# A change to a kernel

A Trainium2 kernel in Tile. Each change is traced through the code before it is run; then its result is given, and at the end why.

## The inputs

From the reference program:

~~~python
D_MODEL = 1024
BATCH = 1
SEQ = 256
DEPTH = 1
CONV_DIM = D_MODEL
CONV_KERNEL = 31
SSM_EXPAND = 2
SSM_DIM = SSM_EXPAND * D_MODEL
SSM_HEAD_DIM = 64
SSM_HEADS = SSM_DIM // SSM_HEAD_DIM
SSM_GROUPS = 4
SSM_STATE = 128
SSM_CONV = 4
SSM_CHUNK = 128
SSM_BC = 2 * SSM_GROUPS * SSM_STATE
FFN_DIM = 2816
FFN_CONV = 3
DN_ALPHA = (2 * DEPTH) ** 0.25
DN_BETA = (8 * DEPTH) ** -0.25
LN_EPS = 1e-5
RMS_EPS = 1e-5
IN_SIZES = (2 * CONV_DIM, SSM_DIM, SSM_DIM + SSM_BC, SSM_HEADS, D_MODEL, D_MODEL)
IN_DIM = sum(IN_SIZES)
MOBA_HEADS = 8
MOBA_HEAD_DIM = 64
MOBA_BLOCK = 256
MOBA_TOPK = 3
MOBA_Q_CHUNK = 64
DIFF_HEADS = 4
DIFF_HEAD_DIM = 64
ATTN_Q_BLOCK = 128
ROPE_THETA = 10000.0
N_GROUPS = 4
EXPERTS_PER_GROUP = 8
N_EXPERTS = N_GROUPS * EXPERTS_PER_GROUP
EXPERT_TOPK = 2
D_EXPERT = 512
NORM_EPS = 1e-6
NEG_INF = -1e30
MOBA_WIDTH = MOBA_HEADS * MOBA_HEAD_DIM
DIFF_QK_WIDTH = DIFF_HEADS * 2 * DIFF_HEAD_DIM
DIFF_V_WIDTH = DIFF_HEADS * 2 * DIFF_HEAD_DIM
def setup_inputs(seed=0):
    out = dict(first_inputs(seed))
    for name, value in second_inputs(seed + 1).items():
        if name != "x":
            out[name + "_2"] = value
    return out
def setup_inputs(seed=0):
    import zlib
    import numpy as np
    out = dict(_drawn_inputs(seed))
    spreads = {}
    factors = {'conv_dw_b': 6.866,
     'conv_ln_g': 5.606,
     'conv_ln_b': 8.0,
     'ssm_conv_b': 8.0,
     'ssm_d': 8.0,
     'ssm_norm_w': 3.841,
     'ffn_dw_b': 6.535,
     'b_ada_2': 2.769,
     'norm1_g_2': 8.0,
     'lambda_q1_2': 6.506,
     'lambda_k1_2': 5.391,
     'lambda_k2_2': 5.193,
     'diff_subln_g_2': 8.0,
     'norm2_g_2': 4.307,
     'b_group_2': 6.414,
     'b_expert_2': 8.0,
     'final_g_2': 2.947}
    for name, (base, spread) in spreads.items():
        noise = np.random.default_rng([zlib.crc32(name.encode()), seed]).standard_normal(out[name].shape)
        drawn = base * np.exp(spread * noise) if base else spread * noise
        out[name] = jnp.asarray(drawn.astype(out[name].dtype))
    for name, factor in factors.items():
        out[name] = (out[name] * factor).astype(out[name].dtype)
    return out
~~~

## The kernel

This version passes the check below. Parts that the changes do not touch are left out, as marked.

~~~python
import math
from contextlib import ExitStack
import numpy as np
import concourse.bass as bass
import concourse.tile as tile
from concourse import mybir
from concourse._compat import with_exitstack
from concourse.masks import make_identity
F32 = mybir.dt.float32
F32R = mybir.dt.float32r
BF16 = mybir.dt.bfloat16
U32 = mybir.dt.uint32
I32 = mybir.dt.int32
AF = mybir.ActivationFunctionType
ALU = mybir.AluOpType
AX = mybir.AxisListType
PSUM = bass.MemoryType.PSUM
P = 128
T = 256
D = 1024
KD = 8
NH = 32
NE = 32
CAP = 64
UNIT = 2048
HALF = 1024
HL = 4
RING, RINGX, RINGA, RINGC, RINGB = 5, 5, 3, 4, 5
FFN = 2816
CK = 31
LN_EPS = 1e-5
RMS_EPS = 1e-5
NORM_EPS = 1e-6
ALPHA = 2.0 ** 0.25
LAM_INIT = 0.8 - 0.6 * math.exp(-0.3 * 0)
NEG = -1e30
def _units():
    u = []
    def chan(name, src, col, n, kt=8):
        step = min(n, UNIT // kt)
        for j in range(n // step):
            u.append((f"{name}{j}", src, 0, kt, col + step * j, step))
    def tok(name, src, col, kt):
        for k in range(0, kt, 4):
            u.append((f"{name}_{k // 4}", src, k, min(4, kt - k), col, 512))
    for j in range(4):
        chan(f"glu{j}a", "w_in", 256 * j, 256)
        chan(f"glu{j}g", "w_in", 1024 + 256 * j, 256)
    xb = 4096
    for g in range(4):
        u.append((f"bc{g}", "w_in", 0, 8, (xb + 2048 + 128 * g, xb + 2560 + 128 * g), 256))
        chan(f"xs{g}", "w_in", xb + 512 * g, 512)
        tok(f"z{g}", "w_in", 2048 + 512 * g, 8)
    chan("ga", "w_in", 7200, 1024)
# ... lines 55 to 64 left out
    for n in range(2):
        tok(f"dn{n}", "w_ffn_down", 512 * n, 22)
    for i, s in enumerate(("qm", "km", "vm", "qd", "kd", "vd")):
        tok(s, "w_in_2", 512 * i, 8)
    chan("gm", "w_in_2", 3072, 1024)
    chan("gd", "w_in_2", 4096, 1024)
    chan("pm", "w_proj_moba_2", 0, 1024, 4)
    chan("pd", "w_proj_diff_2", 0, 1024, 4)
    for n in range(2):
        tok(f"wu{n}", "w_out_2", 512 * n, 8)
    return u
UNITS = _units()
OFFSET = {}
# ... lines 78 to 81 left out
PP = [
# ... lines 83 to 87 left out
PPO = {}
for _l in (PP, PP2):
    _o = 0
    for _n, _w in _l:
        PPO[_n] = (_l is PP2, _o)
        _o += _w
NPP, NPP2 = (sum(w for _, w in l) for l in (PP, PP2))
RS = [
# ... lines 96 to 98 left out
RSO = {}
# ... lines 100 to 103 left out
NRS = _o
ROWS = ["ln_in_g", "ln_in_b", "ln1_g", "ln1_b", "ln2_g", "ln2_b", "final_g_2"]
def _unit(w, k0, kt, c, n):
    w = w[k0 * P:(k0 + kt) * P]
    w = np.concatenate([w[:, s:s + n // 2] for s in c], axis=1) if isinstance(c, tuple) else w[:, c:c + n]
    return w.reshape(kt, P, n).transpose(1, 0, 2).reshape(-1)
def layout(inp):
    a = {k: np.asarray(v) for k, v in inp.items()}
    sq = {k: (v[0] if k not in ("ln_in_g", "ln_in_b", "final_g_2") else v) for k, v in a.items()}
    out = {"x": sq["x"]}
    out["stream"] = np.concatenate([_unit(sq[s], k0, kt, c, n) for _, s, k0, kt, c, n in UNITS])
    w = sq["w_in"][:, 7168:7200]
    out["w_dt"] = np.ascontiguousarray(w.reshape(8, P, 32).transpose(1, 0, 2))
    r = np.concatenate([sq["w_group_2"], sq["w_expert_2"]], axis=1)
    out["w_route"] = np.ascontiguousarray(r.reshape(8, P, 36).transpose(1, 0, 2))
    ex = np.empty((NE, 3, 2, P, UNIT), np.float32)
    for i, n in enumerate(("w_gate_2", "w_up_2")):
        ex[:, i] = sq[n].reshape(NE, 2, 4, P, 512).transpose(0, 1, 3, 2, 4).reshape(NE, 2, P, UNIT)
    ex[:, 2] = sq["w_down_2"].reshape(NE, 4, P, 2, 512).transpose(0, 3, 2, 1, 4).reshape(NE, 2, P, UNIT)
    out["experts"] = ex.reshape(-1)
    for key, group in (("pp", PP), ("pp2", PP2)):
        cols = []
        for n, width in group:
            v = sq[n]
            if n in ("conv_dw_w", "ssm_conv_w", "ffn_dw_w"):
                v = v.reshape(v.shape[0], -1, P).transpose(2, 1, 0).reshape(P, width)
            else:
                v = v.reshape(width, P).T
            cols.append(v)
        out[key] = np.ascontiguousarray(np.concatenate(cols, axis=1))
    out["rs"] = np.concatenate([sq[n].reshape(-1) for n, _ in RS])[None]
    out["rows"] = np.stack([sq[n].reshape(-1) for n in ROWS])
    inv = (1.0 / (np.float32(10000.0) ** (np.arange(0, 64, 2, dtype=np.float32) / np.float32(64)))).astype(np.float32)
    ang = np.arange(T, dtype=np.float32)[:, None] * inv[None, :]
    c, s = np.cos(ang).astype(np.float32), np.sin(ang).astype(np.float32)
    out["rope"] = np.concatenate([c, c, -s, s], axis=1)
    return out
class Act:
    def __init__(self, f=None, h=None, l=None):
        self.f, self.h, self.l = f, h, l
class Halves:
    def __init__(self, *parts):
        self.parts = parts
    def __getitem__(self, i):
        p, k, *r = i
        return self.parts[k // 4][(p, k % 4, *r)]
@with_exitstack
def block_kernel(ctx, tc, I, out, modes):
    nc = tc.nc
    V, S, G, PE = nc.vector, nc.scalar, nc.gpsimd, nc.tensor
    const = ctx.enter_context(tc.tile_pool(name="const", bufs=1, reuse_waits="tile"))
    ring = ctx.enter_context(tc.tile_pool(name="ring", bufs=RING, reuse_waits="tile"))
    tmp = ctx.enter_context(tc.tile_pool(name="tmp", bufs=2, reuse_waits="tile"))
    mm = ctx.enter_context(tc.tile_pool(name="mm", bufs=4, space=PSUM))
    sm = ctx.enter_context(tc.tile_pool(name="sm", bufs=2, space=PSUM))
    ss = ctx.enter_context(tc.tile_pool(name="ss", bufs=2, space=PSUM))
    ehl = ctx.enter_context(ExitStack())
    hl = ehl.enter_context(tc.tile_pool(name="hl", bufs=HL, reuse_waits="tile"))
    dense = ctx.enter_context(ExitStack())
    dcon = dense.enter_context(tc.tile_pool(name="dcon", bufs=1, reuse_waits="tile"))
    def bank(pool, name):
        return pool.tile([P, 512], F32, tag="b", name=name)
    def stream(name):
        if name in ready:
            return ready[name][0], name
        off, kt, n = OFFSET[name]
        w = ring.tile([P, UNIT], F32, tag="w", name=f"w_{name}")
        src = I["stream"][off:off + P * kt * n].rearrange("(p m) -> p m", p=P)
        nc.sync.dma_start(w[:, :kt * n], src)
        return w[:, :kt * n].rearrange("p (k n) -> p k n", k=kt), name
    pp = dcon.tile([P, NPP], F32, name="pp")
    rs = dcon.tile([P, NRS], F32, name="rs")
    pp2 = const.tile([P, NPP2], F32, name="pp2")
    res = const.tile([P, 2, D], F32, name="res")
    ident = const.tile([P, P], F32, name="ident")
    make_identity(nc, ident)
    neghalf = const.tile([P, 16], F32, name="neghalf")
    V.memset(neghalf, -0.5)
    def par(name, i=0, n=1):
        second, o = PPO[name]
        return (pp2 if second else pp)[:, o + i:o + i + n]
    def row(name, pool):
        r = pool.tile([P, D], F32, tag="row", name=f"r_{name}", bufs=2)
        i = ROWS.index(name)
        nc.sync.dma_start(r, I["rows"][i:i + 1, :].to_broadcast([P, D]))
        return r
    def rsqrt(out, in_, scale, eps):
        n = out.free_size()
        first = V.tensor_scalar(out, in_, scale, eps, op0=ALU.mult, op1=ALU.add).ins
        e = neghalf[:, :n]
        if len(out.shape) == 3:
            e = e.rearrange("p (a b) -> p a b", a=out.shape[1])
        G.tensor_tensor(out, out, e, op=ALU.pow)
        return first
    def mode_of(name):
        return modes.get(name, 3)
    sg_pool = dense.enter_context(tc.tile_pool(name="sg", bufs=2, reuse_waits="tile"))
    ada_pool = sg_pool
    def split(h, l, f):
        a = S.activation(h, f, AF.Copy)
        return a.ins, V.tensor_tensor(l, f, h.bitcast(F32), op=ALU.subtract).ins
    def split_act(a, kt, step=4):
        for k in range(0, kt, step):
            s = slice(k, min(kt, k + step))
            split(a.h[:, s], a.l[:, s], a.f[:, s])
    def act(pool, kt, name, tags=("ah", "al"), f=None):
        return Act(f, *(pool.tile([P, kt, T], F32R, tag=t, name=f"{name}_{t}") for t in tags))
    def passes(w, name):
# ... lines 212 to 223 left out
        for i, (ks, cs) in enumerate(cuts):
            h, l = (hl.tile([P, HALF], F32R, tag=t, name=f"{t}_{name}_{i}")[:, :len(ks) * len(cs)]
# ... lines 226 to 229 left out
    def order(cuts, c0, n):
        return [(k, part, w[:, k - ks[0], c0 - cs[0]:c0 - cs[0] + n]) for ks, cs, ps_ in cuts if c0 in cs
                for some in (ps_[:2], ps_[2:]) for k in ks for part, w in some]
    def keep_warm(n, pool, name):
        b = bank(pool, f"warm_{name}")
        for _ in range(n):
            PE.matmul(b[:, :P], ident, ident, start=True, stop=True)
    ready = {}
    def prepare(name):
        w, _ = stream(name)
        ready[name] = (w, passes(w, name))
# ... lines 241 to 257 left out
        def part(u, t, kt, ps_):
            m = order(ps_, 0, 512)
            for j, (k, p_, wp) in enumerate(m):
                PE.matmul(banks[t], getattr(x, p_)[:, u + k, t * P:(t + 1) * P], wp,
                          start=(u == 0 and j == 0), stop=(u + kt == ktot and j == len(m) - 1))
# ... lines 263 to 273 left out
    def units(name, n):
        return [f"{name}{j}" for j in range(n)]
    def to_chan(src, evac, name, kt=8):
        for k in range(0, kt, 2):
            b = bank(sm, f"tr_{name}_{k}").rearrange("p (c t) -> p c t", c=2)
            for c in range(2):
                for t in range(2):
                    PE.transpose(b[:, c, t * P:(t + 1) * P], src(t, k + c), ident)
            evac(k, b)
    def affine_split(a, scale, bias, name):
        def evac(k, ps_):
            f = a.f[:, k:k + 2] if a.f is not None else sg_pool.tile([P, 2, T], F32, tag="sg", name=f"f_{name}{k}")
            for c in range(2):
                if k % 4:
                    a.last = V.tensor_scalar(f[:, c, :], ps_[:, c, :], scale(k + c), bias(k + c), op0=ALU.mult, op1=ALU.add).ins
                else:
                    a.act = S.activation(f[:, c, :], ps_[:, c, :], AF.Identity, scale=scale(k + c), bias=bias(k + c)).ins
            if a.f is None:
                a.act, a.last = split(a.h[:, k:k + 2], a.l[:, k:k + 2], f)
        return evac
    rstd = []
    def mean_rstd(x, name, eps=LN_EPS):
        st = tmp.tile([P, 2, 6], F32, tag="bnst", name=f"st_{name}")
        for h in range(2):
            V.bn_stats(st[:, h, :], x[:, h * 512:(h + 1) * 512])
        mv = tmp.tile([P, 2], F32, tag="mv", name=f"mv_{name}")
        V.bn_aggr(mv, st)
        r = tmp.tile([P, 1], F32, tag="rst", name=f"rs_{name}", bufs=4)
        rstd.append(rsqrt(r, mv[:, 1:2], 1.0, eps))
        return mv[:, 0:1], r
    def norm_rows(xn, src, t, name, kind, eps=LN_EPS):
        x = src[:, t, :]
        if kind == "ln":
            mean, r = mean_rstd(x, f"{name}{t}", eps)
            if t == 0 and name in ("in", "ln1"):
                nm = tmp.tile([P, 1], F32, tag="nm", name=f"nm_{name}{t}")
# ... lines 310 to 312 left out
        r = tmp.tile([P, 1], F32, tag="rst", name=f"rs_{name}{t}", bufs=4)
        s2 = tmp.tile([P, 1], F32, tag="s2", name=f"s2_{name}{t}")
# ... lines 315 to 319 left out
    def affine_rows(dst, src, g, b, eng):
        for t in range(2):
            eng.tensor_tensor(dst[:, t, :], src[:, t, :], g, op=ALU.mult)
            eng.tensor_tensor(dst[:, t, :], dst[:, t, :], b, op=ALU.add)
    def chan4(x, t, k, name):
        b = bank(sm, f"tr_{name}_{t}{k}").rearrange("p (c t) -> p c t", c=4)
        for c in range(4):
            last = PE.transpose(b[:, c, :], x[:, t, (k + c) * P:(k + c + 1) * P], ident).ins
        return b, last
    def to_chan_split(x, a, scale, bias, name, banks, after):
        for t in range(2):
            tok = slice(t * P, (t + 1) * P)
# ... lines 332 to 341 left out
    def scale_bias(dst, src, scale, bias):
        S.activation(dst, src, AF.Identity, scale=scale, bias=bias)
    cpad = dcon.tile([P, 8, 32], F32, name="cpad")
    V.memset(cpad, 0.0)
    silu_c = const.tile([P, 8], F32, name="silu_c")
    lam = const.tile([P, 4], F32, name="lam")
    mod = const.tile([P, 48], F32, name="mod")
    def load_ada(n, w):
        for i, v in enumerate(w):
            off = OFFSET[f"ada{n}_{i}"][0]
            nc.sync.dma_start(v, I["stream"][off:off + P * UNIT].rearrange("(p m) -> p m", p=P))
            ready[f"ada{n}_{i}"] = (v.rearrange("p (k n) -> p k n", k=4), None)
    pending = []
    def step(n=1):
        for _ in range(n):
            pending.pop(0)()
    def total(n, a):
        b = bank(sm, f"sum_ada{n}")
        for c in range(4):
            PE.matmul(b[:, c:c + 1], a[:, c * P:(c + 1) * P], ones[:, 0:1], start=True, stop=True)
        V.tensor_tensor(mod[:, 4 * n:4 * n + 4], b[:, :4], par("b_ada_2", 4 * n, 4), op=ALU.add)
    def ada(n, pool=mm):
        ps_ = bank(pool, f"ps_ada{n}")
        for i in range(2):
            w, _ = stream(f"ada{n}_{i}")
            for q in range(4):
                PE.matmul(ps_[32 * q:32 * q + 32, :], cpad[:, 4 * i + q, :], w[:, q, :], start=(i == 0), stop=(i == 1))
        got = []
        def evac():
            got.append(ada_pool.tile([P, 512], F32, tag="ada", name=f"sb_ada{n}", bufs=1))
            S.activation(got[0], ps_, AF.Copy)
        pending.append(evac)
        pending.append(lambda: total(n, got[0]))
    def ada_v(n):
        a = ada_pool.tile([P, 512], F32, tag="adv", name=f"sb_ada{n}", bufs=1)
        for i in range(2):
            w, _ = stream(f"ada{n}_{i}")
            for q in range(4):
                c = silu_c[:, 4 * i + q:4 * i + q + 1]
                if i + q:
                    V.scalar_tensor_tensor(a, w[:, q, :], c, a, op0=ALU.mult, op1=ALU.add)
                else:
                    V.tensor_scalar(a, w[:, q, :], c, None, op0=ALU.mult)
        return lambda: total(n, a)
    def mod_rows(col, pool, name):
        got = []
        for h in range(2):
            b = bank(pool, f"mr_{name}{h}")
            for c in range(4):
                PE.matmul(b[:, c * P:(c + 1) * P], col[:, 4 * h + c:4 * h + c + 1].to_broadcast([P, P]), ident,
                          start=True, stop=True)
            got.append(b)
        return got
    fetched, rings = [], {"ring": ring}
    slots_ = ["ringx"] * RINGX + ["ringa"] * RINGA + ["ringc"] * RINGC + ["ring"] * RING + ["ringb"] * RINGB
    def prefetch(n):
        while n > 0 and len(fetched) < 6 * NE:
            n -= 1
            c = len(fetched)
            e, i = 2 * (c // 12) + c % 2, (c % 12) // 2
            which = slots_.pop(next(j for j, r in enumerate(slots_) if c < 6 * NE - 12 or r != "ring"))
            slots_.append(which)
            w = rings[which].tile([P, UNIT], F32, tag="w", name=f"we_{e}_{i}")
            off = (6 * e + i) * P * UNIT
            src = I["experts"][off:off + P * UNIT].rearrange("(p m) -> p m", p=P)
            step_ = UNIT // 4 if e == NE - 1 and i > 2 else UNIT
            for j in range(0, UNIT, step_):
                nc.sync.dma_start(w[:, j:j + step_], src[:, j:j + step_])
            fetched.append(w.rearrange("p (k n) -> p k n", k=4))
    erw = ctx.enter_context(ExitStack())
    with ExitStack() as e1:
        b1 = e1.enter_context(tc.tile_pool(name="b1", bufs=1, reuse_waits="tile"))
        hT = act(b1, 8, "hT")
        vpad = b1.tile([P, 8, T + CK - 1], F32, tag="vpad", name="vpad")
        cacc = b1.tile([P, 8, T], F32, tag="cacc", name="cacc")
        ynT = Act(b1.tile([P, 16, T], F32, tag="ynT", name="ynT"))
        gate = {n: b1.tile([P, 8, T], F32, name=f"gate_{n}") for n in ("ga", "gb")}
        acs = b1.tile([P, T], BF16, name="acs")
        nacs = b1.tile([P, 2, 32], F32, name="nacs")
        dt = b1.tile([P, 2, 32], F32, name="dt")
        a_ = b1.tile([P, 2, 32], F32, name="a_")
        dec = b1.tile([P, 2, 32], F32, name="dec")
        with tc.tile_pool(name="pre", bufs=1, reuse_waits="tile") as pre:
            w_dt = pre.tile([P, 8, 32], F32, name="w_dt")
            x_sb = pre.tile([P, 2, D], F32, name="x_sb")
# ... lines 427 to 429 left out
            xn0 = pre.tile([P, 2, D], F32, name="xn0")
            hT.f = pre.tile([P, 8, T], F32, name="hTf")
# ... lines 432 to 438 left out
            with tc.issue_after(hT.last), tc.issue_after(hT.act):
                ident_b = dcon.tile([P, P], BF16, name="ident_b")
                V.tensor_copy(ident_b, ident)
                ones = dcon.tile([P, P], F32, name="ones")
                V.memset(ones, 1.0)
                upper = dcon.tile([P, P], F32, name="upper")
                G.affine_select(out=upper, in_=ones, pattern=[[1, P]], compare_op=ALU.is_ge, fill=0.0, base=0, channel_multiplier=-1)
                strict = dcon.tile([P, P], F32, name="strict")
                G.affine_select(out=strict, in_=ones, pattern=[[-1, P]], compare_op=ALU.is_gt, fill=0.0, base=0, channel_multiplier=1)
                before_b = const.tile([P, P], BF16, name="before_b")
                V.tensor_tensor(before_b, upper, ident, op=ALU.subtract)
                pick = dcon.tile([P, 32], BF16, name="pick")
                V.tensor_tensor(pick, ident[:, 0:32], ident[:, 32:64], op=ALU.add)
                V.tensor_tensor(pick, pick, ident[:, 64:96], op=ALU.add)
                ones_b = const.tile([P, P], BF16, name="ones_b")
                V.memset(ones_b, 1.0)
                strict_b = dcon.tile([P, P], BF16, name="strict_b")
                V.tensor_scalar(strict_b, strict, NEG, None, op0=ALU.mult)
                slots = const.tile([P, CAP], F32, name="slots")
# ... lines 458 to 462 left out
            for j in range(4):
                pa, pg = gemm_chan([f"glu{j}a0", f"glu{j}g0"], hT)
                sg = sg_pool.tile([P, 2, T], F32, tag="sg", name=f"sg{j}")
# ... lines 466 to 472 left out
            wd = [pre.tile([P, 8, 32], F32R, name=f"w_dt_{i}") for i in "hl"]
# ... lines 474 to 478 left out
            dtT = pre.tile([32, T], F32, name="dtT")
# ... lines 480 to 483 left out
            def s32(name):
                return pre.tile([P, 2, 32], F32, name=name)
# ... lines 486 to 500 left out
            lt = pre.tile([P, 64], F32, name="lt")
# ... lines 502 to 509 left out
            ah = pre.tile([P, 32], F32, name="ah")
# ... lines 511 to 513 left out
            a3 = pre.tile([P, 2, 3, 32], F32, name="a3")
# ... lines 515 to 518 left out
            rest = pre.tile([P, T], F32, name="rest")
# ... lines 520 to 527 left out
        def tap(i, k):
            o = cacc[:, i, :]
            if k == 0:
                V.tensor_scalar(o, vpad[:, i, 0:T], par("conv_dw_w", i * CK), par("conv_dw_b", i), op0=ALU.mult, op1=ALU.add)
            else:
                V.scalar_tensor_tensor(o, vpad[:, i, k:k + T], par("conv_dw_w", i * CK + k), o, op0=ALU.mult, op1=ALU.add)
        def conv4(dst, ps_, c):
            S.activation(dst, ps_, AF.Identity, scale=par("ssm_conv_w", 4 * c + 3), bias=par("ssm_conv_b", c))
            for s in range(1, 4):
                V.scalar_tensor_tensor(dst[:, s:], ps_[:, :T - s], par("ssm_conv_w", 4 * c + 3 - s), dst[:, s:],
                                       op0=ALU.mult, op1=ALU.add)
        ssd = {}
        with tc.tile_pool(name="grp", bufs=1, reuse_waits="tile") as grp:
            def ssd_in(g):
                (pbc,) = gemm_chan([f"bc{g}"], hT)
                bcT = grp.tile([P, 2, T], F32, tag="bcT", name=f"bcT{g}", bufs=2)
# ... lines 544 to 546 left out
                xsT = grp.tile([P, 4, T], F32, tag="xsT", name=f"xsT{g}")
# ... lines 548 to 551 left out
                zs = grp.tile([P, 2, 512], F32, tag="zs", name=f"zs{g}", bufs=2)
# ... lines 553 to 555 left out
            def ssd_core(g):
                bcT, xsT, zs = ssd.pop(g)
                h8 = slice(8 * g, 8 * g + 8)
                xh = grp.tile([P, 2, 512], F32, tag="xh", name=f"xh{g}")
                xd = grp.tile([P, 2, 512], F32, tag="xd", name=f"xd{g}")
# ... lines 561 to 572 left out
                b0 = grp.tile([P, P], F32, tag="b0", name=f"b0{g}")
                S.activation(b0, pb[:, :P], AF.Copy)
                xw = grp.tile([P, 512], F32, tag="xw", name=f"xw{g}")
# ... lines 576 to 579 left out
                st = grp.tile([P, 512], F32, tag="st", name=f"st{g}")
                S.activation(st, pst, AF.Copy)
                yg = grp.tile([P, 2, 512], F32, tag="yg", name=f"yg{g}")
                for c in range(2):
# ... lines 584 to 586 left out
                    cb = grp.tile([P, P], F32, tag="cb", name=f"cb{g}{c}", bufs=2)
                    S.activation(cb, pcb[:, :P], AF.Copy)
                    ems = []
                    for q in range(2):
                        psg = bank(ss, f"sg{g}{c}{q}").rearrange("p (h l) -> p h l", h=4)
                        em = grp.tile([P, 4, P], F32, tag="em", name=f"em{g}{c}{q}", bufs=2)
# ... lines 593 to 607 left out
                    yo = grp.tile([P, 512], F32, tag="xw", name=f"yo{g}{c}")
# ... lines 609 to 615 left out
                    s2 = grp.tile([P, 1], F32, tag="gs2", name=f"gs2{g}{c}", bufs=2)
                    S.activation(yo, y, AF.Square, accum_out=s2)
                    r = grp.tile([P, 1], F32, tag="gr", name=f"gr{g}{c}", bufs=2)
                    rsqrt(r, s2, 1.0 / 512, RMS_EPS)
                    S.activation(y, y, AF.Copy, scale=r)
                def evac(k, ps_):
                    for i in range(2):
                        S.activation(ynT.f[:, 4 * g + k + i, :], ps_[:, i, :], AF.Copy, scale=par("ssm_norm_w", 4 * g + k + i))
# ... lines 624 to 640 left out
        rw = erw.enter_context(tc.tile_pool(name="rw", bufs=1, reuse_waits="tile", side="right"))
        late = e1.enter_context(tc.tile_pool(name="late", bufs=1, reuse_waits="tile"))
        ynT.h, ynT.l = (late.tile([P, 16, T], F32R, tag=f"ynT_{i}", name=f"ynT_{i}") for i in "hl")
        split_act(ynT, 16)
        def ssm_out(j):
            (ps_,) = gemm_chan([f"ws{2 * j}", f"ws{2 * j + 1}"], ynT)
            gt = gate["gb"][:, 2 * j:2 * j + 2, :]
            V.scalar_tensor_tensor(gt, gt, 1.0, ps_, op0=ALU.add, op1=ALU.mult)
# ... lines 649 to 654 left out
        def pair_sums(x, name):
            s_ = sg_pool.tile([P, 2, T], F32, tag="sg", name=f"pair_{name}")
            V.tensor_tensor(s_, x[:, 0:2, :], x[:, 2:4, :], op=ALU.add)
            for i in (4, 6):
                V.tensor_tensor(s_, s_, x[:, i:i + 2, :], op=ALU.add)
            return s_
# ... lines 661 to 675 left out
        crs = late.tile([P, 2], F32, name="crs")
# ... lines 677 to 689 left out
        for n, i in ((4, "h"), (5, "l")):
            w = late.tile([P, 2, UNIT], F32, tag=f"ynT_{i}", name=f"w_ada{n}")
            load_ada(n, (w[:, 0], w[:, 1]))
        rg, rb = row("ln1_g", rw), row("ln1_b", rw)
        mixhl = b1.tile([P, 16, T], F32R, tag="ynT", name="mixhl")
# ... lines 695 to 710 left out
    with ExitStack() as e2:
        b2 = e2.enter_context(tc.tile_pool(name="b2", bufs=1, reuse_waits="tile"))
        xn1 = b2.tile([P, 2, D], F32, tag="xn1", name="xn1")
        first, last = (norm_rows(xn1, res, t, "ln1", "ln", 4 * LN_EPS) for t in range(2))
# ... lines 715 to 721 left out
        w_ada = [b2.tile([P, UNIT], F32, name=f"w_ada{i}") for i in range(3)]
        class Last:
            def __getitem__(self, i):
                return cv[0][i[0], i[1] - 20, i[2]]
        guT.f = Last()
        for j in range(11):
# ... lines 728 to 731 left out
            if j == 2:
# ... lines 733 to 736 left out
                load_ada(7, (w_ada[2], b2.tile([P, UNIT], F32, tag="xn1", name="w_ada3")))
            cv = []
            for b, ps_ in enumerate(banks):
                o = b2.tile([P, 2, T], F32, tag=f"cv{b}", name=f"cv{b}_{j}", bufs=2)
# ... lines 741 to 750 left out
        load_ada(8, [b2.tile([P, UNIT], F32, tag=i, name=f"w_ada8{i}") for i in ("ah", "al")])
# ... lines 752 to 760 left out
        xr = ring.tile([P, UNIT], F32, tag="w", name="xr").rearrange("p (t c) -> p t c", t=2)
# ... lines 762 to 774 left out
    with ExitStack() as e3:
        dense.close()
        b3o = e3.enter_context(tc.tile_pool(name="b3o", bufs=1, reuse_waits="tile"))
        sg_pool = e3.enter_context(tc.tile_pool(name="sg2", bufs=2, reuse_waits="tile"))
        ec = e3.enter_context(ExitStack())
        dcon = ec.enter_context(tc.tile_pool(name="dcon2", bufs=1, reuse_waits="tile"))
        ada_pool = dcon
        ident_b = dcon.tile([P, P], BF16, name="ident_b2")
        ones = dcon.tile([P, P], F32, name="ones2")
        mask_b = dcon.tile([P, P], BF16, name="mask_b")
        rs = dcon.tile([P, 36], F32, name="rs2")
        w_rt = dcon.tile([P, 8, 36], F32, name="w_rt")
        rope = dcon.tile([P, 2, 128], F32, name="rope")
        eo = e3.enter_context(ExitStack())
        b3 = eo.enter_context(tc.tile_pool(name="b3", bufs=1, reuse_waits="tile"))
        eu = eo.enter_context(ExitStack())
        b3u = eu.enter_context(tc.tile_pool(name="b3u", bufs=1, reuse_waits="tile"))
        uT = act(b3u, 8, "uT", f=b3.tile([P, 8, T], F32, tag="gate_gm", name="uTf"))
        nc.sync.dma_start(rope, I["rope"].rearrange("(t p) c -> p t c", p=P))
        ob = RSO["b_group_2"]
# ... lines 795 to 803 left out
        rings["ringx"] = ctx.enter_context(tc.tile_pool(name="ringx", bufs=RINGX, reuse_waits="tile", side="right"))
        gate2 = {n: b3.tile([P, 8, T], F32, tag=f"gate_{n}", name=f"gate_{n}") for n in ("gm", "gd")}
        att = eu.enter_context(tc.tile_pool(name="att", bufs=1, reuse_waits="tile"))
        erot = eu.enter_context(ExitStack())
        rot = erot.enter_context(tc.tile_pool(name="rot", bufs=1, reuse_waits="tile"))
        def rotated(name):
            o = (b3o if name in ("qm", "km", "kd") else att).tile([P, 4, T], F32, tag=name, name=f"{name}T")
            for t, ps_ in enumerate(gemm_tok(name, uT, 8, early=2 * (name == "qm"))):
                p4 = ps_.rearrange("p (h s d) -> p h s d", h=8, s=2)
                ab2 = rot.tile([P, 2, 512], F32, tag=f"r{t}", name=f"r{t}_{name}")
# ... lines 814 to 826 left out
        def values(name):
            o = (b3o if name == "vm" else att).tile([P, 2, 512], F32, tag=name, name=f"{name}V")
            for t, ps_ in enumerate(gemm_tok(name, uT, 8)):
                S.activation(o[:, t, :], ps_, AF.Copy)
            return o
        def softmax_parts(qT, kT, i, name):
# ... lines 833 to 840 left out
            for h in range(2):
                mx = sof.tile([P, 2], F32, tag="mx", name=f"mx_{name}{i}{h}", bufs=4)
# ... lines 843 to 845 left out
                pr = sof.tile([P, 384], F32, tag="pr", name=f"pr_{name}{i}{h}", bufs=4)
                sm_ = sof.tile([P, 2], F32, tag="sums", name=f"su_{name}{i}{h}", bufs=4)
# ... lines 848 to 852 left out
        def transposed(pr, name):
            tb = bank(sm, f"pt_{name}")
            for i in range(3):
                PE.transpose(tb[:, i * P:(i + 1) * P], pr[:, i * P:(i + 1) * P], ident)
            o = sof.tile([P, 384], F32, tag="pT", name=f"pT_{name}", bufs=3)
            V.tensor_copy(o, tb[:, :384])
            return o
        halves = (slice(0, P), slice(P, 384))
        def gates(n):
            for j in range(4):
                (ps_,) = gemm_chan([f"{n}{j}"], uT)
                S.activation(gate2[n][:, 2 * j:2 * j + 2, :], ps_, AF.Tanh, scale=0.5)
                if n == "gm":
                    prefetch(1)
# ... lines 867 to 884 left out
        sof = eu.enter_context(tc.tile_pool(name="sof", bufs=1, reuse_waits="tile"))
# ... lines 886 to 902 left out
        ds = att.tile([P, 2, 4], F32, name="ds")
        gsub = att.tile([P, 1], F32, name="gsub")
        V.tensor_scalar(gsub, par("diff_subln_g_2"), 1.0 - LAM_INIT, None, op0=ALU.mult)
        for i in range(4):
# ... lines 907 to 919 left out
            for t in range(2):
                sq = sg_pool.tile([P, 2, T], F32, tag="sg", name=f"sq{i}{t}")
# ... lines 922 to 924 left out
        def evac3(k, ps_):
            h = odT.h[:, k:k + 2, :]
            S.activation(h, ps_, AF.Copy, scale=gsub)
            V.scalar_tensor_tensor(odT.l[:, k:k + 2, :], ps_, gsub, h.bitcast(F32), op0=ALU.mult, op1=ALU.subtract)
# ... lines 929 to 935 left out
        moe = ctx.enter_context(tc.tile_pool(name="moe", bufs=1, reuse_waits="tile", side="right"))
        rings["ringa"] = ctx.enter_context(tc.tile_pool(name="ringa", bufs=RINGA, reuse_waits="tile", side="right"))
        def osb(name):
            return moe.tile([P, 2, 512], F32, tag="osb", name=name)
        g1 = osb("g1")
        g2 = moe.tile([P, 2, 512], F32, name="g2")
        for h, b in enumerate(mod_rows(mod[:, 16:24], sm, "g1")):
            S.activation(g1[:, h], b, AF.Copy)
        s2 = moe.tile([P, 8], F32, name="s2")
        V.tensor_scalar(s2, mod[:, 32:40], 1.0, None, op0=ALU.add)
        V.tensor_tensor(s2, s2, par("norm2_g_2", 0, 8), op=ALU.mult)
        rq = moe.tile([P, 2, 2], F32, name="rq")
        wr = moe.tile([P, 8, 36], F32, name="wr")
# ... lines 949 to 952 left out
        lgb = moe.tile([P, 36], F32, name="lgb")
        V.tensor_tensor(lgb, shw[:, :36], rs, op=ALU.add)
        prefetch(RINGA)
        mgT = Act(None, *(Halves(*(b3o.tile([P, 4, T], F32R, tag=t, name=f"mgT_{t}") for t in tags))
# ... lines 957 to 966 left out
        rings["ringc"] = ctx.enter_context(tc.tile_pool(name="ringc", bufs=RINGC, reuse_waits="tile", side="right"))
        for n in range(2):
            hh = slice(n * 512, (n + 1) * 512)
            for t, ps_ in enumerate(gemm_tok(f"wu{n}", mgT, 8, early=n)):
                g = sg_pool.tile([P, 512], F32, tag="sg", name=f"wug{n}{t}")
# ... lines 972 to 976 left out
    moe2 = ctx.enter_context(tc.tile_pool(name="moe2", bufs=1, reuse_waits="tile"))
    rings["ringb"] = ctx.enter_context(tc.tile_pool(name="ringb", bufs=RINGB, reuse_waits="tile"))
    prefetch(RING + RINGB)
    def small(name, shape, dt=F32):
        return moe2.tile([P, *shape], dt, name=name)
# ... lines 982 to 987 left out
    rt = er.enter_context(tc.tile_pool(name="rt", bufs=1, reuse_waits="tile"))
    def temp(name, shape, dt=F32):
        return rt.tile([P, *shape], dt, tag=name, name=name)
# ... lines 991 to 995 left out
    def top(x, name):
        m8, i8, p8 = temp(f"m_{name}", [8]), temp(f"i_{name}", [8], U32), temp(f"p_{name}", [8])
        V.max(out=m8, in_=x)
        V.max_index(out=i8, in_max=m8, in_values=x)
        V.tensor_copy(p8, i8)
        return m8, p8
    xT = [moe2.tile([P, 1024], F32, tag="xg", name="x2T0"), osb("x2T1").rearrange("p a b -> p (a b)")]
# ... lines 1003 to 1021 left out
    def gather(p):
        oh = moe2.tile([P, 2, 2, CAP], F32, tag="oh", name=f"oh{p}")
        xb = [bank(ss, f"xg{p}{h}") for h in range(2)]
        if p:
            for t in range(2):
                place_x(p, oh, t)
            for h in range(2):
                for t in range(2):
                    for k in range(4 * h, 4 * h + 4):
                        collect(oh, xb, k, t)
        return oh, xb
    def place(dst, p, t, w):
        for e in range(2):
            q = slice(2 * p + e, 2 * p + e + 1)
            i = V.tensor_scalar(dst[:, t, e], slots, pos[:, t, q], w(q), op0=ALU.is_equal, op1=ALU.mult)
        return i.ins
    def place_x(p, oh, t):
        return place(oh, p, t, lambda q: r2[:, t:t + 1])
    def collect(oh, xb, k, t):
        c = slice((k % 4) * P, (k % 4 + 1) * P)
        PE.matmul(xb[k // 4][:, c], res[:, t, k * P:(k + 1) * P], oh[:, t].rearrange("p e c -> p (e c)"),
                  start=(k % 4 == 0 and t == 0), stop=(k % 4 == 3 and t == 1))
    def spread(p, xb):
        xg = moe2.tile([P, 8, P], F32, tag="xg", name=f"xg{p}")
        for k in range(8):
            src = xb[k // 4][:, (k % 4) * P:(k % 4 + 1) * P]
            if k % 2:
                V.tensor_scalar(xg[:, k, :], src, s2[:, k:k + 1], mod[:, 24 + k:25 + k], op0=ALU.mult, op1=ALU.add)
            else:
                scale_bias(xg[:, k, :], src, s2[:, k:k + 1], mod[:, 24 + k:25 + k])
        return xg
# ... lines 1053 to 1061 left out
        oh = [temp(f"oh{t}{i}", [32]) for i in range(2)]
# ... lines 1063 to 1078 left out
    def weights():
        for t, (gm, em, oh) in enumerate(found):
            ng, gs, w, gx = temp(f"ng{t}", [2]), temp(f"gs{t}", [1]), temp(f"w{t}", [2]), temp(f"gx{t}", [4])
            V.tensor_scalar(ng[:, 0:1], gm[:, 0:1], -1.0, None, op0=ALU.mult)
# ... lines 1083 to 1087 left out
            V.tensor_tensor(w[:, 1:2], w[:, 1:2], w[:, 0:1], op=ALU.mult)
            V.tensor_scalar(wte[:, t], oh[0], w[:, 0:1], None, op0=ALU.mult)
            V.scalar_tensor_tensor(wte[:, t], oh[1], w[:, 1:2], wte[:, t], op0=ALU.mult, op1=ALU.add)
        PE.matmul(ppos[:, 64:96], ones_b, selb[:, 0], start=True, stop=False)
        PE.matmul(ppos[:, 64:96], ones_b, selb[:, 1], start=False, stop=True)
        cmax = temp("cmax", [1])
        V.tensor_reduce(cmax, ppos[:, 64:96], axis=AX.X, op=ALU.max)
        V.tensor_copy(cmax_i, cmax)
        V.scalar_tensor_tensor(wover, pos, float(CAP), wte, op0=ALU.is_ge, op1=ALU.mult)
    with tc.issue_after(placed):
        weights()
    er.close()
    mo3 = ctx.enter_context(tc.tile_pool(name="mo3", bufs=1, reuse_waits="tile"))
    def hid(name):
        return mo3.tile([P, 512], F32, tag="hid", name=name)
    def hdt(name):
        return mo3.tile([P, 4, P], F32, tag="hdT", name=name)
    def past_capacity():
        full = nc.values_load(cmax_i[0:1, 0:1], min_val=0, max_val=T)
        with tc.If(full > CAP):
            every_expert()
    def every_expert():
        xr = ring.tile([P, 2, D], F32, tag="w", name="xr2")
        for t in range(2):
            V.tensor_scalar(xr[:, t], res[:, t], r2[:, t:t + 1], None, op0=ALU.mult)
        hT2 = ring.tile([P, 8, T], F32, tag="w", name="hT2")
        for k in range(0, 8, 2):
            b = bank(ss, f"tr_h2_{k}").rearrange("p (c t) -> p c t", c=2)
            for c in range(2):
                for t in range(2):
                    PE.transpose(b[:, c, t * P:(t + 1) * P], xr[:, t, (k + c) * P:(k + c + 1) * P], ident)
                scale_bias(hT2[:, k + c, :], b[:, c, :], s2[:, k + c:k + c + 1], mod[:, 24 + k + c:25 + k + c])
        ecount = moe.tile([P, 1], F32, name="ecount")
        V.memset(ecount, 0.0)
        with tc.For_i(0, NE, 1) as e:
            msk = mo3.tile([P, 2, NE], F32, name="msk")
            wcol = moe.tile([P, 2], F32, name="wcol")
            V.tensor_scalar(msk, slots[:, None, :NE].to_broadcast([P, 2, NE]), ecount, None, op0=ALU.is_equal)
            V.tensor_tensor(msk, msk, wover, op=ALU.mult)
            V.tensor_reduce(wcol, msk, axis=AX.X, op=ALU.add)
            V.tensor_scalar(ecount, ecount, 1.0, None, op0=ALU.add)
            def unit(i, t):
                u = ring.tile([P, UNIT], F32, tag="w", name=f"wo_{i}{t}")
                nc.sync.dma_start(u, I["experts"][bass.ds(e * (6 * P * UNIT) + i * (P * UNIT), P * UNIT)].rearrange("(p m) -> p m", p=P))
                return u.rearrange("p (k n) -> p k n", k=4)
            for t in range(2):
                pgu = [bank(sm, f"og{t}{i}") for i in range(2)]
                for i in range(4):
                    u = unit(i, t)
                    for k in range(4):
                        PE.matmul(pgu[i // 2], hT2[:, 4 * (i % 2) + k, t * P:(t + 1) * P], u[:, k, :],
                                  start=(i % 2 == 0 and k == 0), stop=(i % 2 == 1 and k == 3))
                hd = hid(f"ohid{t}")
                S.activation(hd, pgu[0], AF.Silu)
                V.tensor_tensor(hd, hd, pgu[1], op=ALU.mult)
                b = bank(ss, f"oht{t}")
                for f in range(4):
                    PE.transpose(b[:, f * P:(f + 1) * P], hd[:, f * P:(f + 1) * P], ident)
                hdT = hdt(f"ohdT{t}")
                S.activation(hdT, b.rearrange("p (f c) -> p f c", f=4), AF.Copy)
                dg = mo3.tile([P, P], F32, tag="cm", name=f"dg{t}")
                V.tensor_scalar(dg, ident, wcol[:, t:t + 1], None, op0=ALU.mult)
                ob = osb(f"oosb{t}")
                for h in range(2):
                    u = unit(4 + h, t)
                    pd = bank(sm, f"opd{t}{h}")
                    for f in range(4):
                        PE.matmul(pd, hdT[:, f, :], u[:, f, :], start=(f == 0), stop=(f == 3))
                    V.tensor_tensor(ob[:, h, :], pd, g2[:, h, :], op=ALU.mult)
                    PE.matmul(acc[t][h], dg, ob[:, h, :], start=False, stop=False)
    def g2_rows():
        for h, b in enumerate(mod_rows(mod[:, 40:48], sm, "g2")):
            S.activation(g2[:, h], b, AF.Copy)
    acc = [[bank(mm, f"acc{t}{h}") for h in range(2)] for t in range(2)]
    oh, xb = gathered
    xg = spread(0, xb)
    for p in range(NE // 2):
        last = p == NE // 2 - 1
        if last:
            past_capacity()
        w = [fetched[12 * p + 2 * i:12 * p + 2 * i + 2] for i in range(6)]
        ow = mo3.tile([P, 2, 2, CAP], F32, tag="ow", name=f"ow{p}")
        for t in range(2):
            place(ow, p, t, lambda q: wte[:, t, q])
        owf = ow.rearrange("p t e c -> p t (e c)")
        cm = mo3.tile([P, T], F32, tag="cm", name=f"cm{p}")
        b = bank(ss, f"cm{p}")
        for t in range(2):
            PE.transpose(b[:, t * P:(t + 1) * P], owf[:, t, :], ident)
        V.tensor_copy(cm, b[:, :T])
        pgu = [bank(sm, f"pg{p}"), bank(sm, f"pu{p}")]
        for i in range(4):
            for k in range(4):
                for e in range(2):
                    PE.matmul(pgu[i // 2][64 * e:64 * e + 64, :], xg[:, 4 * (i % 2) + k, 64 * e:64 * e + 64], w[i][e][:, k, :],
                              start=(i % 2 == 0 and k == 0), stop=(i % 2 == 1 and k == 3))
        hd = hid(f"hid{p}")
        S.activation(hd, pgu[0], AF.Silu)
        b = bank(ss, f"ht{p}")
        hdT = hdt(f"hdT{p}")
        for j in range(2):
            c = slice(j * T, (j + 1) * T)
            V.tensor_tensor(hd[:, c], hd[:, c], pgu[1][:, c], op=ALU.mult)
            for f in (2 * j, 2 * j + 1):
                PE.transpose(b[:, f * P:(f + 1) * P], hd[:, f * P:(f + 1) * P], ident)
            S.activation(hdT[:, 2 * j:2 * j + 2], b[:, c].rearrange("p (f c) -> p f c", f=2), AF.Copy)
        if last:
            fgr = moe2.tile([P, 2, 512], F32, tag="xg", name="fgr")
            nc.sync.dma_start(fgr.rearrange("p h c -> p (h c)"), I["rows"][len(ROWS) - 1:].to_broadcast([P, D]))
        if p == 0:
            g2_rows()
        ob = osb(f"osb{p}")
        def add_up(h):
            for t in range(2):
                m = PE.matmul(acc[t][h], cm[:, t * P:(t + 1) * P], ob[:, h, :], start=(p == 0), stop=last)
            return m.ins
        def down(h):
            pd = bank(sm, f"pd{p}{h}")
            for f in range(4):
                for e in range(2):
                    PE.matmul(pd[64 * e:64 * e + 64, :], hdT[:, f, 64 * e:64 * e + 64], w[4 + h][e][:, f, :],
                              start=(f == 0), stop=(f == 3))
            V.tensor_tensor(ob[:, h, :], pd, g2[:, h, :], op=ALU.mult)
        down(0)
        if last:
            with tc.issue_after(add_up(0)):
                down(1)
        else:
            down(1)
            add_up(0)
        add_up(1)
        if 8 <= p < 12:
            t, h = (p - 8) // 2, p % 2
            PE.matmul(acc[t][h], ident, res[:, t, h * 512:(h + 1) * 512], start=False, stop=False)
        prefetch(12)
        if not last:
            oh, xb = gather(p + 1)
            xg = spread(p + 1, xb)
    y = ring.tile([P, 2, D], F32, tag="w", name="y")
    yg = ring.tile([P, 2, 512], F32, tag="w", name="yg")
    q = moe.tile([P, 2, 2], F32, name="fq")
    for h in range(2):
        for t in range(2):
            S.activation(y[:, t, h * 512:(h + 1) * 512], acc[t][h], AF.Square, scale=D ** -0.5, accum_out=q[:, t, h:h + 1])
    rr = [moe.tile([P, 1], F32, name=f"fr{t}") for t in range(2)]
    for t, r in enumerate(rr):
        V.tensor_tensor(yg[:, t], acc[t][1], fgr[:, 1], op=ALU.mult)
        V.tensor_scalar(r, q[:, t, 0:1], q[:, t, 1:2], NORM_EPS, op0=ALU.add, op1=ALU.add)
        G.tensor_tensor(r, r, neghalf[:, 0:1], op=ALU.pow)
    for t, r in enumerate(rr):
        V.scalar_tensor_tensor(y[:, t, :512], acc[t][0], r, fgr[:, 0], op0=ALU.mult, op1=ALU.mult)
        S.activation(y[:, t, 512:], yg[:, t], AF.Copy, scale=r)
        for h in range(2):
            hh = slice(h * 512, (h + 1) * 512)
            nc.sync.dma_start(out[t * P:(t + 1) * P, hh], y[:, t, hh])
WSJ = 1
MODES = {n: 4 for n in ("ws0", "ws1", "ws2", "ws3", "wo1_1", "dn1_5", "qm_1", "glu0a0")}
def kernel(**inputs):
    import concourse.bacc as bacc
    from concourse.bass_utils import run_bass_kernel_spmd as run
    arrays = {f"in_{k}": v for k, v in layout(inputs).items()}
    nc = bacc.Bacc("TRN2", target_bir_lowering=False, num_devices=1)
    I = {k[3:]: nc.dram_tensor(k, v.shape, mybir.dt.from_np(v.dtype), kind="ExternalInput").ap() for k, v in arrays.items()}
    o = nc.dram_tensor("out_0", (T, D), F32, kind="ExternalOutput").ap()
    with tile.TileContext(nc) as tc:
        block_kernel(tc, I, o, MODES)
    r = run(nc, [arrays], core_ids=[0])
    return r.results[0]["out_0"].reshape(1, T, D)
~~~

## The check

Each version is built for the chip and then run in the instruction-level simulator with its race detector on. The run must end, and the outputs must be finite and agree with the reference within bounds. A version can fail by a data race, a semaphore race, a deadlock, NaN or inf, wrong values, a read of memory that it has not written, or a refusal by the build. The simulator fills memory that was never written with NaN and refuses most reads of bytes that still belong to an earlier tile. Tile gives a tile its slot at its first write; tiles of one tag take their slots in the order in which the code first writes them, while other ready work may be reordered; a deadlock over slots is found when the kernel is built.

## Change 1, to the kernel above

~~~diff
--- before.py
+++ after.py
@@ -25,7 +25,7 @@
 UNIT = 2048
 HALF = 1024
 HL = 4
-RING, RINGX, RINGA, RINGC, RINGB = 5, 5, 3, 4, 5
+RING, RINGX, RINGA, RINGC, RINGB = 5, 5, 3, 4, 6
 FFN = 2816
 CK = 31
 LN_EPS = 1e-5
@@ -1161,6 +1161,16 @@
     acc = [[bank(mm, f"acc{t}{h}") for h in range(2)] for t in range(2)]
     oh, xb = gathered
     xg = spread(0, xb)
+    waiting = None
+    done = None
+    def after(ins):
+        return tc.issue_after(ins) if ins is not None else ExitStack()
+    def add_up(cm, obs, hs=(0, 1), stop=False):
+        for h in hs:
+            for i, o in enumerate(obs):
+                for t in range(2):
+                    m = PE.matmul(acc[t][h], cm[:, t * P:(t + 1) * P], o[:, h, :], start=False, stop=stop and i == 1)
+        return m.ins
     for p in range(NE // 2):
         last = p == NE // 2 - 1
         if last:
@@ -1170,59 +1180,71 @@
         for t in range(2):
             place(ow, p, t, lambda q: wte[:, t, q])
         owf = ow.rearrange("p t e c -> p t (e c)")
-        cm = mo3.tile([P, T], F32, tag="cm", name=f"cm{p}")
-        b = bank(ss, f"cm{p}")
-        for t in range(2):
-            PE.transpose(b[:, t * P:(t + 1) * P], owf[:, t, :], ident)
-        V.tensor_copy(cm, b[:, :T])
         pgu = [bank(sm, f"pg{p}"), bank(sm, f"pu{p}")]
-        for i in range(4):
-            for k in range(4):
-                for e in range(2):
-                    PE.matmul(pgu[i // 2][64 * e:64 * e + 64, :], xg[:, 4 * (i % 2) + k, 64 * e:64 * e + 64], w[i][e][:, k, :],
-                              start=(i % 2 == 0 and k == 0), stop=(i % 2 == 1 and k == 3))
+        with after(done):
+            for i in range(4):
+                for k in range(4):
+                    for e in range(2):
+                        m = PE.matmul(pgu[i // 2][64 * e:64 * e + 64, :], xg[:, 4 * (i % 2) + k, 64 * e:64 * e + 64], w[i][e][:, k, :],
+                                      start=(i % 2 == 0 and k == 0), stop=(i % 2 == 1 and k == 3))
         hd = hid(f"hid{p}")
         S.activation(hd, pgu[0], AF.Silu)
-        b = bank(ss, f"ht{p}")
-        hdT = hdt(f"hdT{p}")
-        for j in range(2):
-            c = slice(j * T, (j + 1) * T)
-            V.tensor_tensor(hd[:, c], hd[:, c], pgu[1][:, c], op=ALU.mult)
-            for f in (2 * j, 2 * j + 1):
-                PE.transpose(b[:, f * P:(f + 1) * P], hd[:, f * P:(f + 1) * P], ident)
-            S.activation(hdT[:, 2 * j:2 * j + 2], b[:, c].rearrange("p (f c) -> p f c", f=2), AF.Copy)
+        with after(m.ins):
+            if waiting:
+                m = add_up(*waiting)
+            else:
+                for t in range(2):
+                    for h in range(2):
+                        m = PE.matmul(acc[t][h], ident, res[:, t, h * 512:(h + 1) * 512], start=True, stop=False).ins
+        with after(m):
+            b = bank(ss, f"ht{p}")
+            hdT = hdt(f"hdT{p}")
+            for j in range(2):
+                c = slice(j * T, (j + 1) * T)
+                V.tensor_tensor(hd[:, c], hd[:, c], pgu[1][:, c], op=ALU.mult)
+                for f in (2 * j, 2 * j + 1):
+                    m = PE.transpose(b[:, f * P:(f + 1) * P], hd[:, f * P:(f + 1) * P], ident).ins
+                S.activation(hdT[:, 2 * j:2 * j + 2], b[:, c].rearrange("p (f c) -> p f c", f=2), AF.Copy)
         if last:
             fgr = moe2.tile([P, 2, 512], F32, tag="xg", name="fgr")
             nc.sync.dma_start(fgr.rearrange("p h c -> p (h c)"), I["rows"][len(ROWS) - 1:].to_broadcast([P, D]))
-        if p == 0:
-            g2_rows()
-        ob = osb(f"osb{p}")
-        def add_up(h):
+        with after(m):
+            if p == 0:
+                g2_rows()
+            if not last:
+                oh, xb = gather(p + 1)
+                xg = spread(p + 1, xb)
+            b = bank(ss, f"cm{p}")
             for t in range(2):
-                m = PE.matmul(acc[t][h], cm[:, t * P:(t + 1) * P], ob[:, h, :], start=(p == 0), stop=last)
-            return m.ins
+                m = PE.transpose(b[:, t * P:(t + 1) * P], owf[:, t, :], ident).ins
+            wpl = mo3.tile([P, 1], F32, tag="wpl", name=f"wpl{p}")
+            V.tensor_reduce(wpl, b[:, :T], axis=AX.X, op=ALU.add)
+            cm = mo3.tile([P, T], F32R, tag="cm", name=f"cm{p}")
+            V.tensor_scalar(cm, b[:, :T], 0.0, None, op0=ALU.not_equal)
+        obs = [moe.tile([P, 2, 512], F32R, tag=t, name=f"{t}{p}") for t in ("osb", "obl")]
         def down(h):
             pd = bank(sm, f"pd{p}{h}")
             for f in range(4):
                 for e in range(2):
-                    PE.matmul(pd[64 * e:64 * e + 64, :], hdT[:, f, 64 * e:64 * e + 64], w[4 + h][e][:, f, :],
-                              start=(f == 0), stop=(f == 3))
-            V.tensor_tensor(ob[:, h, :], pd, g2[:, h, :], op=ALU.mult)
-        down(0)
+                    m = PE.matmul(pd[64 * e:64 * e + 64, :], hdT[:, f, 64 * e:64 * e + 64], w[4 + h][e][:, f, :],
+                                  start=(f == 0), stop=(f == 3))
+            o = hid(f"ob{p}{h}")
+            V.scalar_tensor_tensor(o, pd, wpl, g2[:, h, :], op0=ALU.mult, op1=ALU.mult)
+            split(obs[0][:, h, :], obs[1][:, h, :], o)
+            return m.ins
+        with after(m):
+            done = down(0)
         if last:
-            with tc.issue_after(add_up(0)):
+            with after(done):
+                done = add_up(cm, obs, (0,), True)
+            with after(done):
                 down(1)
+            add_up(cm, obs, (1,), True)
         else:
-            down(1)
-            add_up(0)
-        add_up(1)
-        if 8 <= p < 12:
-            t, h = (p - 8) // 2, p % 2
-            PE.matmul(acc[t][h], ident, res[:, t, h * 512:(h + 1) * 512], start=False, stop=False)
+            with after(done):
+                done = down(1)
+            waiting = (cm, obs)
         prefetch(12)
-        if not last:
-            oh, xb = gather(p + 1)
-            xg = spread(p + 1, xb)
     y = ring.tile([P, 2, D], F32, tag="w", name="y")
     yg = ring.tile([P, 2, 512], F32, tag="w", name="yg")
     q = moe.tile([P, 2, 2], F32, name="fq")
@@ -1246,7 +1268,7 @@
     import concourse.bacc as bacc
     from concourse.bass_utils import run_bass_kernel_spmd as run
     arrays = {f"in_{k}": v for k, v in layout(inputs).items()}
-    nc = bacc.Bacc("TRN2", target_bir_lowering=False, num_devices=1)
+    nc = bacc.Bacc("TRN2", target_bir_lowering=False, num_devices=1, dynamic_dma_scratch_size=2048)
     I = {k[3:]: nc.dram_tensor(k, v.shape, mybir.dt.from_np(v.dtype), kind="ExternalInput").ap() for k, v in arrays.items()}
     o = nc.dram_tensor("out_0", (T, D), F32, kind="ExternalOutput").ap()
     with tile.TileContext(nc) as tc:
~~~

### Trace

1. Hunks, in order.
 - `RINGB` goes 5 to 6: one more 8 KiB slot in `ringb`, and `prefetch(RING + RINGB)` asks for 11.
 - New `waiting`, `done`, `after` and a deferred `add_up(cm, obs, ...)` that writes the four `acc` banks of `mm` with `start=False`.
 - In the loop, the cm transposes move behind the next gather. The gate/up matmuls get an order edge. `add_up(*waiting)` for pair p-1 runs after the gate/up matmuls of pair p. At p=0 an `ident` by `res` product opens the `acc` banks.
 - `cm` becomes F32R 0/1, and new `wpl` [P,1] holds the weight. `obs` is two F32R tiles of `moe`, tags `osb` and `obl`. `down` stages through `hid` (tag `hid`).
 - The residual adds at p=8..11 go, and the last trip has its own add order.
 - `dynamic_dma_scratch_size=2048` is set on `Bacc`.

2. Space. Added per partition: 8 KiB in `ringb`, 4 KiB for `obl`, and a small padded `wpl`. That is about 12 KiB. The Trainium skill's SBUF page puts the descriptor scratch at 16 KiB per partition; if the new argument sets that size in bytes, about 14 KiB is freed. The full total cannot be formed, because pool contents are partly left out.

3. Ring slots. There are 5+5+3+4+6 = 23 slots. At p=0 the loop reads units 0..11, and later `prefetch(12)` reaches 35 if the hidden calls filled 23. Unit c takes the slot of c-23, at most 11, already read. From c=180 the `ring` pool is skipped, leaving 18 slots for 12 units. Their earlier tenants belong to pair 14 or before, and pair 14's own units end at 179, so they are requested earlier on the sync queue. No cycle here.

4. `acc` start state. At p=0, `waiting` is None, so four matmuls with `start=True` each cover a full 512-column bank. `first_mm` clears the bank's bits over all quadrants and overwrites. Everything later is `start=False`, and each `acc` bank has one group. The residual is added once, since the p=8..11 block is removed. Count and value agree.

5. Does the 0/1 split keep the value? `ow` holds, per slot row after the transpose, at most one nonzero weight over 256 tokens. `wpl` sums that row and gives the weight; `not_equal` 0 gives 1 at that token. `wpl * pd * g2` placed by 1 equals the old product. An empty slot has `wpl` 0 and row 0. The h and l parts go in as F32R against F32R `cm`, so operand types match, and 0/1 is exact.

6. Middle trip, p=5, slots with one buffer. `hid5` is read by its transposes, then `ob50` takes tag `hid`. `split` reads it, then `ob51` takes it. `cm4` is last read by `add_up(*waiting)`, written before `cm5`. `osb4` and `obl4` have the same last reader, ahead of the `obs5` writes. `xg6` takes tag `xg` after the gate/up matmuls of 5. The `ss` banks go ht5, xg60, xg61, cm5; each predecessor is read by printed code standing before the wanting tile. The order closes without a cycle.

7. At p=0, `g2_rows` takes two `sm` banks after pg0 and pu0. Silu and the two multiplies read those and come earlier. `g2` is written before `down(0)` reads it. Fine.

8. Last trip, p=15. `waiting` is `(cm14, obs14)`, set at the end of trip 14 and not yet consumed. The trip begins with `if last: past_capacity()`, before the gate/up matmuls and before `add_up(*waiting)`. What does the `If` body claim? `every_expert` takes `ob = osb(f"oosb{t}")`, which is `moe.tile(..., tag="osb")` in a `bufs=1` pool. It also takes `dg = mo3.tile([P, P], F32, tag="cm", ...)`, again `bufs=1`.

9. Who holds those slots then? `osb14` holds `moe`/`osb` and `cm14` holds `mo3`/`cm`. Both are written in trip 14. Their only matmul reads are in `add_up(*waiting)` of trip 15, which the code writes after the `If`. In the version before, `add_up(0)` and `add_up(1)` ran within trip 14, so both slots were free when the `If` came. The removed block carried that release.

10. Can the scheduler lift `add_up(cm14, obs14)` ahead of the `If`? It sits in `with after(m.ins)`, with `m` the last gate/up matmul of trip 15. That matmul writes `pu15`, an `sm` bank of tag `b`. The `If` body first writes `og..` and `opd..` of the same pool and tag, earlier in code, and same-tag first writes keep code order. So `pg15` and `pu15` come after the body's `sm` tiles. Besides, the body has `PE.matmul(acc[t][h], dg, ...)` on the same `acc` banks earlier in program order, so the deferred add must follow it. Both routes bar lifting.

11. The cycle: `dg0` needs `cm14` released; the release needs the deferred add; that add needs gate/up 15 and the body's `acc` writes; these need the `If` body, which contains `dg0`. The same ring goes through `oosb0` and `osb14`. The `If` is scheduled as one unit, so nothing outside can be slipped between its instructions. Whether capacity is exceeded at run time is irrelevant, since the body is always traced and given slots.

12. Remaining places. `hid14` staging is finished by `split` before the body's `ohid0`. `fgr` takes `xg` after the gate/up matmuls of 15. The final adds end each `acc` group with `stop`. Nothing further shows.

13. Weighing: steps 8 to 11 give a slot cycle fixed by program order, independent of data and timing, and met while the kernel is built. A lack of space cannot be ruled out in full, but the scratch saving appears to cover the growth. The expected outcome is a deadlock over tags `cm` and `osb` at the `If` of the last trip.

Verdict before the run: it deadlocks (chance of passing: 4 in 100).

### Result

The version deadlocked.

~~~text
DeadlockException: Deadlock detected!
Tile dg0_10727 (needed by I-10638, BassTileConditionalBlock from kernel.py::1107) is waiting for a slot of tag 'cm' of pool 'mo3' (bufs=1); all of that tag's slots are held by cm14_10589.
Tile fgr_10864 (needed by I-10865, InstDMACopy from kernel.py::1210) is waiting for a slot of tag 'xg' of pool 'moe2' (bufs=1); all of that tag's slots are held by xg15_10575.
If the tiles on a line above must be live at the same time, raise bufs= for their tag or give some of them another tag.
  line 1274, in kernel: with tile.TileContext(nc) as tc:
~~~

## Trying a fix

Steps 8 to 11 found it: `dg0_10727`, inside conditional block I-10638, waits for `cm14_10589`, whose release is traced after the block. `fgr_10864` (I-10865) waits for `xg15_10575`, read by gate/up 15 behind the same block. Pair 14 must be added before `past_capacity()`, once.

~~~diff
--- before.py
+++ after.py
@@ -1175,4 +1175,6 @@
         last = p == NE // 2 - 1
         if last:
+            with after(done):
+                done = add_up(*waiting)
             past_capacity()
         w = [fetched[12 * p + 2 * i:12 * p + 2 * i + 2] for i in range(6)]
@@ -1191,5 +1193,7 @@
         S.activation(hd, pgu[0], AF.Silu)
         with after(m.ins):
-            if waiting:
+            if last:
+                m = m.ins
+            elif waiting:
                 m = add_up(*waiting)
             else:
~~~

The flush reads `cm14`, `osb14` and `obl14` for the last time before the block, so `dg0` and `oosb0` get slots; gate/up 15 can then release `xg15`. The new branch prevents a second addition of pair 14 and keeps `m` an instruction. `hid`, `hdT`, `sm` and `ss` tenants already have earlier readers. The remaining risks are the SBUF total, left-out lines and numerical or race faults that the deadlock hid; they weigh less than the closed cycle. Chance of passing: 85 in 100.

The patched version passed the check.

The run confirms that with pair 14's add before the block the build finishes and the outputs pass; the patched version was not run on a chip. It cures the fault for the check. The chance that pair 14's add runs behind gate/up 15 is given up; pairs 0 to 13 stay deferred. Deferral through `waiting` ends at that call, and no other printed place needs mending. The two hunks were tested only together.

## Why change 1 failed

The deciding rule: a tile's slot frees only after its last use, and same-tag first writes keep code order. A reader that is traced behind a conditional block and also ordered after it, as pair 14's add is through gate/up 15 and the `sm` tag, therefore cannot free a slot that the block wants. Before the change, `add_up(0)` and `add_up(1)` ran in the trip that wrote `cm` and `ob`, so both slots had had their last readers when `past_capacity()` was traced.

On a chip. The build stops while the instructions are being ordered, so no program exists and nothing reaches a chip.

The trace in hindsight. The verdict was right, and the run of the patched version bears it out. Steps 8 to 11 decided it. Recounted: 23 ring slots, 18 without `ring`, 14 KiB of scratch freed if the argument is bytes, and 4 KiB for `obl`. Step 12 closed `fgr` by its order behind gate/up 15; the message shows it stuck downstream of the block. The patched version settles the space doubt of step 2 and keeps the 0/1 `cm` of step 5 and the residual start of step 4. Step 5 rested on left-out lines that fill `pos`, and step 3 on an assumed hidden prefetch total. The message does not name the `osb` branch of step 11, so no run confirmed it separately.

To carry over. When a loop's last use of a tile is deferred to the next trip, check whether a conditional block written between them needs a slot of the same tag while none is free, and whether the deferred use could be ordered before that block. If the use is flushed early, check also what the code at the old place does when it is next reached: it must neither add the pair again nor take the branch for "nothing waiting".
